# A change to a kernel

A Trainium2 kernel in raw Bass. Each change is traced through the code before it is run; then its result is given, and at the end why.

## The inputs

From the reference program:

~~~python
D_MODEL = 1024
BATCH = 1
SEQ = 128
DEPTH = 1
DEC_BATCH = 1
DEC_SEQ = 256
PAST_LEN = 128
GRID_W = 64
N_HEADS_A = 8
HEAD_DIM_A = 64
D_ATT = N_HEADS_A * HEAD_DIM_A
KH_MAX = 8
KW = 16
Q_BLOCK = 128
D_RNN = 512
N_RG_BLOCKS = 8
RG_BLOCK = D_RNN // N_RG_BLOCKS
CONV_W = 4
CONV_PAD = (2, 1)
RG_C = 8.0
N_EXPERTS = 64
TOP_K = 8
N_GROUPS = 8
TOPK_GROUP = 4
D_EXPERT = 256
D_SHARED = 256
ROUTED_SCALE = 2.5
N_MOD = 6
EPS = 1e-6
NEG = -1e30
D_IN = 3 * D_ATT + 2 * D_RNN + 2 * D_MODEL
SPLITS = (D_ATT, 2 * D_ATT, 3 * D_ATT, 3 * D_ATT + D_RNN, 3 * D_ATT + 2 * D_RNN, 3 * D_ATT + 2 * D_RNN + D_MODEL)
kernel_name = "hybrid_natten_rglru_moe_diffusion_step"
~~~

The reference program's inputs, by name, type and shape:

~~~text
x_prompt: float32 [1, 128, 1024]
x_sample: float32 [1, 256, 1024]
cache_k: float32 [1, 1, 128, 8, 64]
cache_v: float32 [1, 1, 128, 8, 64]
state_h_fwd: float32 [1, 1, 512]
state_h_bwd: float32 [1, 1, 512]
c: float32 [1, 1024]
c_ctx: float32 [1024]
norm1_g: float32 [1, 1024]
norm2_g: float32 [1, 1024]
final_g: float32 [1024]
w_ada: float32 [1, 1024, 6144]
b_ada: float32 [1, 6144]
w_in: float32 [1, 1024, 4608]
rpb: float32 [1, 8, 15, 31]
conv_w: float32 [1, 4, 512]
conv_b: float32 [1, 512]
rg_wa: float32 [1, 2, 8, 64, 64]
rg_ba: float32 [1, 2, 512]
rg_wx: float32 [1, 2, 8, 64, 64]
rg_bx: float32 [1, 2, 512]
rg_lam: float32 [1, 2, 512]
w_pa: float32 [1, 512, 1024]
w_pb: float32 [1, 512, 1024]
w_out: float32 [1, 1024, 1024]
w_router: float32 [1, 1024, 64]
b_router: float32 [1, 64]
w_gate_e: float32 [1, 64, 1024, 256]
w_up_e: float32 [1, 64, 1024, 256]
w_down_e: float32 [1, 64, 256, 1024]
w_gate_s: float32 [1, 1024, 256]
w_up_s: float32 [1, 1024, 256]
w_down_s: float32 [1, 256, 1024]
~~~

## The kernel

This version passes the check below. Parts that the changes do not touch are left out, as marked.

~~~python
from contextlib import ExitStack
import concourse.bass as bass
from concourse import mybir
F32 = mybir.dt.float32
BF16 = mybir.dt.bfloat16
I32 = mybir.dt.int32
F32R = mybir.dt.float32r
ALU = mybir.AluOpType
ACT = mybir.ActivationFunctionType
AX = mybir.AxisListType.X
P = 128
D = 1024
KD = D // P
NCTX, NLAT = 128, 256
NTOK = NCTX + NLAT
TT = NTOK // P
H, DH = 8, 64
DATT = H * DH
GW = 64
KH, KW = 8, 16
DRNN = 512
CT = DRNN // P
NE, TOPK, NG = 64, 8, 8
# ... lines 24 to 29 left out
CAP = P
HALF = P // 2
ORDER0, ORDER = "HHHHLLLLLL", "HLLHLHLLHL"
NGRP, EPG, BPG = 4, 16, 10
# ... lines 34 to 39 left out
NSIDE = 2 * NPASS_BLK
# ... lines 41 to 50 left out
CH = 256
# ... lines 52 to 57 left out
def hybrid_step(nc, x_prompt, x_sample, cache_k, cache_v, state_f, state_b, c, c_ctx,
# ... lines 59 to 63 left out
    with ctx:
        KB = 1024
        arena = ctx.enter_context(nc.sbuf_tensor("arena", [P, 207 * 256 + 160], F32))
        base = 16512
        def at(name, shape, kb, dt=F32):
            return nc.alloc_sbuf_tensor_at(name, shape, dt, offset=int(base + kb * KB))
        def sem(name):
            return ctx.enter_context(nc.semaphore(name))
        bank = [ctx.enter_context(nc.psum_tensor(f"bank{i}", [P, 512], F32)) for i in range(8)]
        x_sb = at("x_sb", [P, TT, D], 0)
# ... lines 74 to 121 left out
        EX = 44
# ... lines 123 to 128 left out
        h_lo = at("h_lo", [P, KD, NTOK], EX + 48, F32R)
        h_hi = at("h_hi", [P, KD, NTOK], 24, F32R)
        merged_lo = at("merged_lo", [P, KD, NTOK], EX + 48, F32R)
        merged_hi = at("merged_hi", [P, KD, NTOK], EX + 84.25, F32R)
        merged = at("merged", [P, KD, NTOK], EX + 48)
        h2_t = at("h2_t", [P, KD, NTOK], EX + 48)
# ... lines 135 to 138 left out
        v_sb = at("v_sb", [P, TT, DATT], EX + 84.125)
        ck_raw = at("ck_raw", [P, DATT], EX + 90.125)
        ck_t = at("ck_t", [P, 4, P], EX + 92.125)
        cv_sb = at("cv_sb", [P, DATT], EX + 94.125)
# ... lines 143 to 148 left out
        gate_i = at("gate_i", [P, 2, CT, RC], EX + 129.34375)
        gate_mix = at("gate_mix", [P, 2, D], 12)
# ... lines 151 to 157 stand in the diff
        oa_t = at("oa_t", [P, 4, NTOK], EX + 147.5)
        oa_lo = at("oa_lo", [P, 4, NTOK], EX + 147.5, F32R)
# ... lines 160 to 164 left out
        k_new = at("k_new", [P, DATT], 20)
# ... lines 166 to 182 left out
        a_t = at("a_t", [P, 2 * CAP], EX + 124)
        rank_tab = at("rank_tab", [P, NTAB, 2 * TT], EX + 125)
# ... lines 185 to 192 stand in the diff
        limit[0] = EX + 150.5
        w_router_sb = little("w_router_sb", [P, KD, NE])
        score = little("score", [P, TT, NE])
# ... lines 196 to 236 left out
        fill = little("fill", [P, NSIDE])
# ... lines 238 to 244 left out
        rpb_dram = nc.dram_tensor("rpb_dram", (7 * H, GW * P), F32, kind="Internal").ap()
        h2_dram = nc.dram_tensor("h2_dram", (NTOK, D), F32, kind="Internal").ap()
        y_dram = nc.dram_tensor("y_dram", (2 * NTOK, D), F32, kind="Internal").ap()
        in_order = (6, 7, 0, 1, 8, 9, 2, 3, 4, 5) + tuple(range(10, 18))
        pair = lambda j: [("ada", 8 + 2 * j), ("ada", 9 + 2 * j)]
        chunks = [("ada", i) for i in range(8)] + [("in", j) for j in in_order[:4]] + pair(0) + [("in", j) for j in in_order[4:6]]
        for j in range(1, 8):
            chunks += [("in", in_order[5 + j])] + pair(j)
        chunks += ([("in", j) for j in in_order[13:]] + [("pa", 0), ("pb", 0), ("pa", 1), ("pb", 1)]
                   + [("out", i) for i in range(4)])
        slot, ring_next = [], 2
        for kind, i in chunks:
            if kind == "ada":
                slot.append((0, 1, 2, 3, 4, 5, 0, 1)[i] if i < 8 else SLOTS + i % 2)
            else:
                slot.append(ring_next % SLOTS)
# ... lines 261 to 267 stand in the diff
                 "pa": ("merge_mm", 8 * i + 4), "pb": ("merge_mm", 8 * i + 8), "out": ("out_mm", 3 * (i + 1))}[kind] for kind, i in chunks]
        splits = [n for n, (kind, i) in enumerate(chunks) if kind != "ada" and (kind, i) != ("in", in_order[0])]
        split_no = {n: j for j, n in enumerate(splits)}
        arrival, so_far = [], [0] * (SLOTS + 2)
        for n, (kind, i) in enumerate(chunks):
            so_far[slot[n]] += 16
            arrival.append(so_far[slot[n]])
        S = {n: sem(n) for n in """added cond_loaded vec_loaded cache_loaded bias_loaded block_loaded
            late_loaded router_loaded rpb_loaded
            pool_step ident_made pick_made zero_filled consts mask_made tables_made
            sumsq1 rstd1 xhat1 xt1 sumsq2 rstd2 xhat2 xt2 sumsq3 rstd3
            cond_silu chunk_high chunk_ready ada_mm ada_row m_spread mod_copied h_ctx h_made h_high h_ready scale1_ready vec_mm vec_copied soft_step
            decay_ready w_mm w_evac ckt_mm ckt_evac kn_mm kn_evac kv_stored rpb_stored row_biased
            s_mm max_ready exp_done p_ready pt_mm pt_evac o_mm o_evac
# ... lines 282 to 288 stand in the diff
            at_mm a_ready y_ready x2_ready y_done out_stored""".split()}
        chunk_loaded = [sem(f"chunk_loaded{i}") for i in range(SLOTS + 2)]
# ... lines 291 to 297 left out
            def go(ins):
                count[0] += 1
                ins.then_inc(s, 1)
                eng.wait_ge(s, count[0])
# ... lines 302 to 345 left out
        def split_high(act, n):
# ... lines 347 to 350 left out
            act.activation(chunk_hi[j % HIGHS][:, :], chunk_raw[slot[n]][:, :], ACT.Copy).then_inc(S["chunk_high"], 1)
        def split_low(dve, n):
            j = split_no[n]
            dve.wait_ge(S["chunk_high"], j + 1)
            dve.tensor_tensor(chunk_lo[slot[n]][:, :], chunk_raw[slot[n]][:, :], chunk_hi[j % HIGHS][:, :].bitcast(F32),
                              ALU.subtract).then_inc(S["chunk_ready"], 1)
# ... lines 357 to 367 left out
        def _(sp):
            def load_weights(n):
                kind, i = chunks[n]
                dst, loaded = chunk_raw[slot[n]], chunk_loaded[slot[n]]
                if before_in_slot[n] is not None:
                    sp.wait_ge(S[used[before_in_slot[n]][0]], used[before_in_slot[n]][1])
                cols = slice(i * CH, (i + 1) * CH)
                by_k = dst[:, :].rearrange("p (k n) -> p k n", k=KD)
                if kind == "ada":
                    a, h, r = i // 4, i // 2 % 2, i % 2
# ... lines 378 to 383 stand in the diff
                    w = w_pa if kind == "pa" else w_pb
# ... lines 385 to 391 stand in the diff
            for n in range(len(chunks)):
                load_weights(n)
            def load_gu(x, group, e):
                k, y = slot_of(x, group is None), earlier(x, group is None)
                if group is None:
                    if y is not None:
                        sp.wait_ge(S["gu_used"], y + 1)
                    elif k == RING - 1:
                        sp.wait_ge(S["sh_mm"], TT)
                else:
                    sp.wait_ge(S["gu_used"], group * EPG + (y + 1))
                    sp.sem_inc(S["sp_turn"], 1)
# ... lines 404 to 406 left out
            def load_dn(x, group, e):
                k, y = slot_of(x, group is None), earlier(x, group is None)
                if group is None:
                    if y is not None:
                        sp.wait_ge(S["dn_used"], y + 1)
                else:
                    sp.wait_ge(S["dn_used"], group * EPG + (y + 1))
                    sp.sem_inc(S["sp_turn"], 1)
                sp.dma_start(dn[k][:, :], w_down_e[0, e].rearrange("a (p k) n -> (a p) (k n)", k=2)).then_inc(dn_ready[k], 16)
            def expert_at(n):
                return bass.ds(sp.value_load(seq_expert[0:1, n], min_val=0, max_val=NE - 1), 1)
            sp.wait_ge(S["o_evac"], NSTEP)
            for g, w in enumerate((w_gate_s, w_up_s)):
                sp.dma_start(shared_gu[:, 2048 * g:2048 * g + 2048], w[0].rearrange("(p k) n -> p (k n)", k=KD)).then_inc(S["shared_loaded"], 16)
            sp.wait_ge(S["out_mm"], 12)
            for n, x in enumerate(FIRST_FOUR):
                if n == FIXED - 1:
                    sp.wait_ge(S["sides_mm"], 1)
                    sp.wait_ge(S["h2_stored"], 16 * TT)
                load_gu(x, None, slice(n, n + 1))
                load_dn(x, None, slice(n, n + 1))
            sp.wait_ge(S["passes_ready"], 1)
            passes = sp.value_load(more_i[0:1, 0:1], min_val=0, max_val=MAXPASS - 1) + 1
            late = []
            for u in range(BPG):
                now = [(x, expert_at(slice(x, x + 1))) for x in turns[True][u] if x not in FIRST_FOUR]
                for n, (x, e) in enumerate(now):
                    load_gu(x, None, e)
                    if x == FIXED:
                        sp.dma_start(shared_dn[:, :], w_down_s[0].rearrange("(p k) n -> p (k n)", k=2)).then_inc(S["shared_loaded"], 16)
# ... lines 437 to 461 left out
        def _(pool):
            go = link(pool, S["pool_step"])
            go(pool.memset(ident[:, :], 0.0))
            pool.affine_select(out=ident[:, :], in_=ident[:, :], compare_op=ALU.not_equal, fill=1.0, base=0,
                               pattern=[[-1, P]], channel_multiplier=1).then_inc(S["ident_made"], 1)
# ... lines 467 to 477 left out
            for r in range(2):
                rows = slice(GW * r, GW * r + GW)
                low = col_mask[rows, 0:GW - KW]
                go(pool.affine_select(out=low, in_=low, compare_op=ALU.is_ge, fill=-BIG, base=KW // 2,
                                      pattern=[[1, GW - KW]], channel_multiplier=-1))
                high = col_mask[rows, KW:GW]
                ins = pool.affine_select(out=high, in_=high, compare_op=ALU.is_ge, fill=-BIG, base=KW // 2 - 1 - KW,
                                         pattern=[[-1, GW - KW]], channel_multiplier=1)
# ... lines 486 to 499 left out
            for q in range(NQ):
                go(pool.affine_select(out=fold[:, :], in_=fold[:, :], compare_op=ALU.not_equal, fill=1.0, base=-QW * q,
                                      pattern=[[-1, 2]], channel_multiplier=1))
            go(pool.affine_select(out=fold[:, :], in_=fold[:, :], compare_op=ALU.not_equal, fill=1.0, base=-2,
                                  pattern=[[0, 2]], channel_multiplier=1))
# ... lines 505 to 525 left out
            for a in range(4, 6):
                pool.wait_ge(S["ada_row"], 2 * a + 2)
                if a == 5:
                    pool.wait_ge(S["row_biased"], 16)
# ... lines 530 to 542 stand in the diff
            pool.dma_start(y_dram.rearrange("(t p) d -> p t d", p=P), zeros[:, :].unsqueeze(1).to_broadcast([P, 2 * TT, D])
                           ).then_inc(S["b_zero"], 16)
            go(pool.memset(order_f[:, :], 1.0))
            go(pool.affine_select(out=order_f[:, :], in_=order_f[:, :], compare_op=ALU.is_gt, fill=0.0, base=0,
                                  pattern=[[1, P]], channel_multiplier=-1))
            go(pool.affine_select(out=order_f[:, :], in_=order_f[:, :], compare_op=ALU.not_equal, fill=MARK, base=0,
                                  pattern=[[-1, P]], channel_multiplier=1))
            pool.tensor_copy(order_b[:, :], order_f[:, :]).then_inc(S["tables_made"], 1)
            pool.memset(group_score[:, :, 8:16], LOWEST).then_inc(S["tables_made"], 1)
            def count(out, pattern, base, channel=0):
# ... lines 553 to 560 left out
            pool.tensor_tensor(key_col_bias[:, :], key_col_bias[:, :], fixed_col[:, :], ALU.add).then_inc(S["tables_made"], 1)
# ... lines 562 to 566 left out
            side = lambda ap: ap[:, 2 * BPG:NSIDE].rearrange("p (g u h) -> p g u h", u=BPG // 2, h=2)
# ... lines 568 to 573 left out
            count(side(side_rank)[:, :, 4, :], [[6, late // 8], [1, 2]], HEAVY + EPG - FIXED + 4).then_inc(S["tables_made"], 1)
# ... lines 575 to 579 left out
            count(seq(seq_rank)[:, :, 6:8], [[6, late // 8], [1, 2]], HEAVY + EPG - FIXED + 4).then_inc(S["tables_made"], 1)
            count(expert_no[:, :], [[0, 1]], 0, 1).then_inc(S["tables_made"], 1)
            count(slot_no[:, :], [[1, HALF]], 0).then_inc(S["tables_made"], 1)
# ... lines 583 to 600 left out
            pool.affine_select(out=row_off[:, :], in_=row_off[:, :], compare_op=ALU.is_ge, fill=float(EMPTY + NTOK), base=HALF - 1,
                               pattern=[[0, 1]], channel_multiplier=-1).then_inc(S["tables_made"], 1)
# ... lines 603 to 606 left out
            pool.memset(rank_tab[:, NBLK:NTAB, :], -1.0).then_inc(S["tables_made"], 1)
            pool.wait_ge(S["h2_stored"], 16 * TT)
            pool.wait_ge(S["b_zero"], 16)
            def gather(i, u):
                pool.wait_ge(S["idx_ready"], 2 * i + 2)
                pool.sem_inc(S["pool_turn"], 1)
# ... lines 613 to 615 left out
            def scatter(i, u, first=False):
                pool.wait_ge(S["y_ready"], i + 1)
                if not first:
                    pool.sem_inc(S["pool_turn"], 1)
                if not (isinstance(i, int) and i == 0):
                    pool.wait_ge(S["added"], 16 * i)
                pool.sem_inc(S["pool_turn"], 1)
                pool.indirect_dma_start(y_dram[:, :],
                                        bass.IndirectOffsetOnAxis(ap=slot_row[:, u % UN:u % UN + 1], axis=0),
                                        y_sb[u % 2][:, :], None, bounds_check=2 * NTOK - 1,
                                        oob_is_err=False, compute_op=ALU.add).then_inc(S["added"], 16)
# ... lines 627 to 635 left out
            pool.wait_ge(S["passes_ready"], 1)
# ... lines 637 to 640 left out
            for s in gathered:
                pool.wait_ge(s, passes * (NPASS_BLK // 2 * 16) + 16)
                pool.sem_inc(S["pool_turn"], 1)
            rms(2, S["sumsq3"])
        @block.scalar
        def _(act):
# ... lines 647 to 651 left out
            def squares(n, junk, signal):
                for t in range(TT):
# ... lines 654 to 660 stand in the diff
            act.wait_ge(S["cond_loaded"], 80)
            act.wait_ge(S["zero_filled"], 1)
# ... lines 663 to 665 left out
            for half in range(2):
                for k in range(4 * half, 4 * half + 4):
# ... lines 668 to 670 left out
            for half in range(2):
                act.wait_ge(S["h_ctx"], half + 1)
                act.wait_ge(S["h_made"], half + 1)
                ks = slice(4 * half, 4 * half + 4)
                act.activation(h_hi[:, ks, :], h_t[:, ks, :], ACT.Copy).then_inc(S["h_high"], 1)
            split_high(act, number[("in", in_order[1])])
            split_high(act, number[("in", in_order[2])])
# ... lines 678 to 681 left out
            act.activation(softplus[:, :], abs_lam[:, :], ACT.Ln, bias=one[:, 0:1]).then_inc(S["soft_step"], 1)
            def evacuate(n):
# ... lines 684 to 695 stand in the diff
                        act.wait_ge(S["zero_filled"], 6)
                    act.activation(xr_pad[:, t, 2:2 + NCTX], src[:, 0:NCTX], ACT.Copy)
                    ins = act.activation(xr_pad[:, t, LAT0 + 2:LAT0 + 2 + NLAT], src[:, NCTX:NTOK], ACT.Copy)
                elif j < 10:
                    ins = act.activation(yg[:, 2 * (j - 8) + m, :], src[:, 0:NTOK], ACT.Copy)
                elif j < 14:
                    ins = act.activation(ga[:, 2 * (j - 10) + m, :], src[:, 0:NTOK], ACT.Tanh, scale=0.5)
                else:
                    ins = act.activation(gb[:, 2 * (j - 14) + m, :], src[:, 0:NTOK], ACT.Tanh, scale=0.5)
                ins.then_inc(S["w_evac"], 1)
            def split_after(i):
                split_high(act, number[("in", in_order[i + 2])])
            def grow(n, dst, by):
                for t in range(CT * (n % 2), CT * (n % 2) + CT):
                    act.activation(dst[:, t // CT, t % CT, :], gate_r[:, t // CT, t % CT, :], ACT.Exp, scale=by[:, t:t + 1],
                                   bias=by[:, t:t + 1]).then_inc(S["e2_done" if dst is gate_e else "a_done"], 1)
            def spread_copy(i, dst, scale):
                for n in range(4):
                    act.wait_ge(S["bc_mm"], 4 * i + n + 1)
                    act.activation(dst[:, n // 2, 512 * (n % 2):512 * (n % 2) + 512], bank[(4, 0)[i] + n % 2][:, :],
                                   ACT.Copy, scale=scale).then_inc(S["bc_evac"], 1)
# ... lines 717 to 723 left out
            for n in range(16):
                kind, d, t = n // 8, n // CT % 2, n % CT
                act.wait_ge(S["gates_mm"], n + 1)
                j = kind * 8 + d * CT + t
                act.activation((gate_r, gate_i)[kind][:, d, t, :], bank[(0, 1, 4, 5)[n % 4]][:, 0:RC], ACT.Tanh, scale=0.5,
                               bias=half_b[:, j:j + 1]).then_inc(S["gates_tanh"], 1)
            act.wait_ge(S["gates_tanh"], 16)
# ... lines 731 to 748 left out
            evacuate(12)
            act.wait_ge(S["w_evac"], 12)
            act.activation(yg[:, :, :], yg[:, :, :], ACT.Gelu_apprx_tanh).then_inc(S["gelu_done"], 1)
            evacuate(13)
            split_after(6)
            evacuate(14)
            evacuate(15)
            split_after(7)
            act.wait_ge(S["ckt_mm"], 1)
# ... lines 758 to 767 stand in the diff
            act.wait_ge(S["kn_evac"], 1)
            act.wait_ge(S["w_evac"], FIRST_G)
            act.dma_start(new_k[0, 0].rearrange("s h d -> s (h d)"), k_new[:, :]).then_inc(S["kv_stored"], 16)
            act.dma_start(new_v[0, 0].rearrange("s h d -> s (h d)"), v_sb[:, 0, :]).then_inc(S["kv_stored"], 16)
            act.wait_ge(S["ob_ready"], 1)
            for r in range(2):
                src = bass.AP(rpb_dram.tensor, (1 - r) * H * GW * P + P // 2 - 1, [[P - 1, GW], [GW * P, 6 * H], [1, GW]])
                act.dma_start(bias_sb[GW * r:GW * r + GW, :, :, :].rearrange("p s h c -> p (s h) c"), src).then_inc(S["bias_loaded"], 16)
            evacuated = FIRST_G
            for s in range(NSTEP + 1):
# ... lines 778 to 790 left out
                if s:
                    q, t = unit(s - 1)
                    act.wait_ge(S["o_mm"], s)
                    act.activation(oa_t[:, q, t * P:(t + 1) * P], bank[6 + (s - 1) % 2][:, 0:P], ACT.Copy).then_inc(S["o_evac"], 1)
                    if t == 2:
                        act.wait_ge(S["o_evac"], s)
                        act.activation(oa_hi[:, q, :], oa_t[:, q, :], ACT.Copy).then_inc(S["oa_high"], 1)
# ... lines 798 to 806 left out
                if s == 1:
                    act.activation(ob_hi[:, :, :], ob_t[:, :, :], ACT.Copy).then_inc(S["ob_high"], 1)
            split_high(act, number[("pa", 1)])
            for m in range(KD):
# ... lines 811 to 813 left out
                act.activation(merged_hi[:, m, :], merged[:, m, :], ACT.Copy).then_inc(S["merged_high"], 1)
# ... lines 815 to 819 left out
            act.activation(h_last_rows[:, :], bank[6][0:8, 0:P], ACT.Copy).then_inc(S["hl_copied"], 1)
# ... lines 821 to 826 left out
            act.dma_start(w_router_sb[:, :, :], w_router[0].rearrange("(p k) n -> p k n", k=KD)).then_inc(S["router_loaded"], 16)
            for n in range(number[("out", 2)], number[("out", 3)] + 1):
# ... lines 829 to 835 stand in the diff
            for t in range(TT):
                cond = int(t > 0)
                act.wait_ge(S["xt2"], 2 * t + 2)
                for k in range(4, KD):
                    ins = act.activation(h2_t[:, k, t * P:(t + 1) * P], bank[4 + (2 * t + 1) % 4][:, (k % 4) * P:(k % 4 + 1) * P],
# ... lines 841 to 854 stand in the diff
                act.wait_ge(S["h2r_evac"], 2 * t + 2)
                act.dma_start(h2_dram[t * P:(t + 1) * P, :], h2_row[:, t, :]).then_inc(S["h2_stored"], 16)
# ... lines 857 to 861 left out
            def shared_out(t):
# ... lines 863 to 865 left out
                for half in range(2):
                    act.activation(shared_sb[:, 512 * half:512 * half + 512], bank[5 + half][:, :],
                                   ACT.Copy).then_inc(S["shd_evac"], 1)
            act.wait_ge(S["rank_mm"], 1)
            act.activation(rank_et[:, :], bank[1][0:NE, 0:NTOK], ACT.Copy).then_inc(S["sides_evac"], 1)
# ... lines 871 to 873 left out
            act.activation(gate_et[:, :], bank[6][0:NE, 0:NTOK], ACT.Copy).then_inc(S["sides_evac"], 1)
            shared_silu(1)
            shared_silu(2)
            act.wait_ge(S["passes_ready"], 1)
            passes = act.value_load(more_i[0:1, 0:1], min_val=0, max_val=MAXPASS - 1) + 1
            act.wait_ge(S["h2_stored"], 16 * TT)
            def x_copy(i):
                act.wait_ge(S["xgt_mm"], i + 1)
                act.activation(x_t[:, 0:512], bank[0][:, :], ACT.Copy).then_inc(S["x_first"], 1)
# ... lines 883 to 915 left out
        def _(pe):
# ... lines 917 to 920 left out
            def three_products(out, left, right, start, stop):
                pe.matmul(out, left[1], right[0], start=start, stop=False)
                pe.matmul(out, left[0], right[1], start=False, stop=False)
                return pe.matmul(out, left[0], right[0], start=False, stop=stop)
            pe.wait_ge(S["ident_made"], 1)
            for t in range(TT):
                pe.wait_ge(S["xhat1"], t + 1)
                for k in range(KD):
                    dst = bank[k // 4][:, (k % 4) * P:(k % 4 + 1) * P] if t == 0 else \
# ... lines 930 to 969 left out
            def project(n, ks=range(KD)):
                j, m = project_of[n]
                if n >= 2 and ks[0] == 0:
                    pe.wait_ge(S["w_evac"], n - 1)
                out = bank[2 + n % 2]
                if j == in_order[0]:
                    c = number[("in", j)]
                    if n == 0:
                        pe.wait_ge(chunk_loaded[slot[c]], arrival[c])
                    for k in ks:
                        if n == 0 and k % 4 == 0:
                            pe.wait_ge(S["h_ctx"], k // 4 + 1)
                            pe.wait_ge(S["h_made"], k // 4 + 1)
                        mm = pe.matmul(out[:, 0:NTOK], chunk_raw[slot[c]][:, k * CH + m * P:k * CH + (m + 1) * P], h_t[:, k, :],
# ... lines 984 to 992 stand in the diff
                        pe.wait_ge(S["h_ready"], 2)
                    for k in ks:
                        mm = three_products(out[:, 0:NTOK], [a[:, k * CH + m * P:k * CH + (m + 1) * P] for a in w],
                                            [a[:, k, :] for a in (h_hi, h_lo)], k == 0, k == KD - 1)
                if k == KD - 1:
                    mm.then_inc(S["w_mm"], 1)
            for n in range(6):
                project(n)
# ... lines 1001 to 1003 left out
            for n in range(16):
                kind, d, t = n // 8, n // CT % 2, n % CT
                if n >= 4:
                    pe.wait_ge(S["gates_tanh"], n - 3)
# ... lines 1008 to 1023 left out
            project(14)
            project(15)
            modulate(4, 1)
            pe.wait_ge(S["gates_tanh"], 16)
            pe.wait_ge(S["cache_loaded"], 32)
            for m in range(4):
                mm = pe.transpose(bank[0][:, m * P:(m + 1) * P], ck_raw[:, m * P:(m + 1) * P], ident[:, :])
            mm.then_inc(S["ckt_mm"], 1)
            pe.wait_ge(S["w_evac"], 16)
# ... lines 1033 to 1042 stand in the diff
            pe.wait_ge(S["ada_row"], NADA // 2)
            def scores(s):
                q, t = unit(s)
# ... lines 1046 to 1064 left out
            def values(s):
# ... lines 1066 to 1069 left out
                vs = [v_sb[:, 0, :]] if t == 0 else [v_sb[:, 1, :], v_sb[:, 2, :], cv_sb[:, :]]
# ... lines 1071 to 1075 left out
                mm.then_inc(S["o_mm"], 1)
            def project_parts(lo, hi):
                for n in range(lo // KD, (hi + KD - 1) // KD):
                    project(FIRST_G + n, range(max(lo - n * KD, 0), min(hi - n * KD, KD)))
            pe.wait_ge(S["ckt_evac"], 1)
            pe.wait_ge(S["kn_evac"], 1)
            for s in range(NSTEP):
                lo, hi = parts_through(s - 1) if s else 0, parts_through(s)
                held = 4 if s == NSTEP - 1 else 0
                scores(s)
                if s:
# ... lines 1087 to 1094 left out
            for i in range(2):
                for b, (kind, o) in enumerate((("pa", (oa_hi, oa_lo)), ("pb", (ob_hi, ob_lo)))):
# ... lines 1097 to 1099 left out
                    for m in range(4):
                        if i:
                            pe.wait_ge(S["merge_gated"], 4 * b + m + 1)
                        for k in range(4):
# ... lines 1104 to 1106 left out
                            mm = three_products(bank[4 * b + m][:, 0:NTOK], [a[:, at_m:at_m + P] for a in w],
# ... lines 1108 to 1113 left out
            pe.transpose(bank[6][0:8, 0:P], h_last[:, :], ident[:, :]).then_inc(S["hl_mm"], 1)
            pe.wait_ge(S["bc_evac"], 8)
# ... lines 1116 to 1129 stand in the diff
                for half in range(2):
                    n = 2 * t + half
                    if n >= 4:
                        pe.wait_ge(S["h2_act" if half else "h2_ready"], 1)
                    if n == 2:
                        pe.wait_ge(S["hl_copied"], 1)
                    for j in range(4):
# ... lines 1137 to 1165 stand in the diff
                    mm = pe.transpose(bank[6 + n % 2][:, j * P:(j + 1) * P], h2_t[:, 4 * half + j, t * P:(t + 1) * P], ident[:, :])
                mm.then_inc(S["h2r_mm"], 1)
            def shared_gate_up(t, ks):
                wide = shared_gu[:, :].rearrange("p (g k n) -> p g k n", g=2, n=FE)
                for k in ks:
                    mm = pe.matmul(bank[2 + t % 2][:, :].rearrange("p (g n) -> p g n", g=2), h2_t[:, k, t * P:(t + 1) * P],
# ... lines 1172 to 1199 left out
            pe.wait_ge(S["chosen_ready"], 1)
            pe.wait_ge(S["tables_made"], 3)
            pe.wait_ge(S["score_done"], 1)
# ... lines 1203 to 1210 left out
            mm.then_inc(S["rank_mm"], 1)
# ... lines 1212 to 1256 left out
            def gate_up(u, b, first):
# ... lines 1258 to 1260 left out
                for k in range(KD):
                    for x in experts:
                        at_x = rows_of(x, experts)
                        cols = slice(k * CAP + at_x.start, k * CAP + at_x.stop)
# ... lines 1265 to 1269 left out
            def down(u, b, first):
# ... lines 1271 to 1277 left out
                for half in range(2):
                    for k in range(2):
                        for x in experts:
                            at_x = rows_of(x, experts)
                            cols = slice(k * CAP + at_x.start, k * CAP + at_x.stop)
# ... lines 1283 to 1336 left out
        def _(dve):
# ... lines 1338 to 1372 left out
            for half in range(2):
                ks = slice(4 * half, 4 * half + 4)
# ... lines 1375 to 1436 left out
            for lo, hi, at_tok in ((0, NCTX, 0), (LAT0, RC, NCTX)):
                dst = ob_t[:, :, at_tok:at_tok + hi - lo]
# ... lines 1439 to 1446 left out
            for s in range(NSTEP + 1):
# ... lines 1448 to 1454 left out
                if s < NSTEP:
# ... lines 1456 to 1474 left out
                    for e in range(2):
                        dve.wait_ge(S["exp_done"], 2 * s + e + 1)
                        go(dve.reciprocal(row_inv[:, e:e + 1], row_sum[:, e:e + 1]))
                        dve.tensor_scalar(e_sb[:, e, 0:n], e_sb[:, e, 0:n], row_inv[:, e:e + 1], None, ALU.mult).then_inc(S["p_ready"], 1)
# ... lines 1479 to 1491 left out
            def merged_low(m):
                dve.wait_ge(S["merged_high"], m + 1)
                dve.tensor_tensor(merged_lo[:, m, :], merged[:, m, :], merged_hi[:, m, :].bitcast(F32),
                                  ALU.subtract).then_inc(S["merged_ready"], 1)
            for i in range(2):
                for m in range(4):
                    dve.wait_ge(S["merge_mm"], 8 * i + m + 1)
                    g = ga[:, 4 * i + m, :]
                    dve.scalar_tensor_tensor(g, g, 1.0, bank[m][:, 0:NTOK], ALU.add, ALU.mult).then_inc(S["merge_gated"], 1)
                split_low(dve, number[("out", 0)] if i else number[("pa", 1)])
                for m in range(4):
                    dve.wait_ge(S["merge_mm"], 8 * i + m + 5)
                    g = gb[:, 4 * i + m, :]
                    dve.scalar_tensor_tensor(g, g, 1.0, bank[4 + m][:, 0:NTOK], ALU.add, ALU.mult).then_inc(S["merge_gated"], 1)
                    dve.wait_ge(S["merge_gated"], 8 * i + m + 5)
                    at_m = 4 * i + m
                    dve.tensor_tensor(merged[:, at_m, :], ga[:, at_m, :], gb[:, at_m, :], ALU.add).then_inc(S["merge_done"], 1)
# ... lines 1509 to 1513 left out
            split_low(dve, number[("out", 1)])
            def scale_rows(t):
                cond = int(t > 0)
                dve.wait_ge(S["xt2"], 2 * t + 1)
                for k in range(4):
                    ins = dve.tensor_scalar(h2_t[:, k, t * P:(t + 1) * P], bank[4 + 2 * t % 4][:, k * P:(k + 1) * P],
                                            scale2[:, k, cond:cond + 1], mod_t[:, 3, k, cond:cond + 1], ALU.mult, ALU.add)
                ins.then_inc(S["h2_ready"], 1)
            def normalise2(t):
# ... lines 1523 to 1542 stand in the diff
            scale_rows(2)
            dve.wait_ge(S["tables_made"], 3)
            dve.wait_ge(S["late_loaded"], 32)
            dve.wait_ge(S["score_done"], 1)
            go(dve.tensor_tensor(biased[:, :, :], score[:, :, :], router_b[:, :].unsqueeze(1).to_broadcast([P, TT, NE]), ALU.add))
# ... lines 1548 to 1572 left out
            dve.tensor_copy(chosen_b[:, :, :], chosen[:, :, :]).then_inc(S["chosen_ready"], 1)
# ... lines 1574 to 1580 left out
            dve.wait_ge(S["tables_made"], TABLES)
            dve.wait_ge(S["rank_mm"], 1)
# ... lines 1583 to 1758 left out
~~~

## The check

Each version is built for the chip and then run in the instruction-level simulator with its race detector on. The run must end, and the outputs must be finite and agree with the reference within bounds. A version can fail by a data race, a semaphore race, a deadlock, NaN or inf, wrong values, a read of memory that it has not written, or a refusal by the build. The simulator fills memory that was never written with NaN and refuses most reads of bytes that still belong to an earlier tile.

## Change 1, to the kernel above

~~~diff
--- before.py
+++ after.py
@@ -151,7 +151,7 @@
         xr_pad = at("xr_pad", [P, CT, RC + 3], EX + 105.125)
         yg = at("yg", [P, CT, NTOK], EX + 111.25)
         ga = at("ga", [P, KD, NTOK], EX + 117.25)
-        gated = at("gated", [P, 4, CH], EX + 120)
+        gated = at("gated", [P, 2, 512], EX + 120)
         gb = at("gb", [P, KD, NTOK], EX + 129.25)
         xc = at("xc", [P, CT, RC], EX + 141.4375)
         ob_t = at("ob_t", [P, CT, NTOK], EX + 141.4375)
@@ -185,8 +185,6 @@
         row_tab = at("row_tab", [P, NTAB, TT, 8], EX + 129, BF16)
         onehot = [at(f"onehot{i}", [P, TT, P], EX + 136.75 + 0.75 * i, BF16) for i in range(2)]
         gate_et = at("gate_et", [NE, NTOK], EX + 120)
-        score_pair = at("score_pair", [P, NTOK], EX + 120)
-        pair_fold = at("pair_fold", [P, NE], EX + 116)
         rank_et = at("rank_et", [NE, NTOK], EX + 121.5)
         load_et = at("load_et", [NE, P], EX + 123)
         place[0] = EX + 138.25
@@ -261,7 +259,8 @@
                 ring_next += 1
         before_in_slot = [max((m for m in range(n) if slot[m] == slot[n]), default=None) for n in range(len(chunks))]
         number = {c: n for n, c in enumerate(chunks)}
-        project_of = [(j, m) for j in in_order for m in range(TT if j in (4, 5) else 2)]
+        project_of = [(j, m) for j in in_order for m in range({4: 1, 5: TT}.get(j, 2))]
+        VALUE_BANK = (2, 3, 5)
         through = {j: n + 1 for n, (j, m) in enumerate(project_of)}
         NPROJ, FIRST_G = len(project_of), through[5]
         used = [{"ada": ("ada_mm", i + 1), "in": ("w_mm", through.get(i, 0) if kind == "in" else 0),
@@ -282,7 +281,7 @@
             conv_done gates_mm gates_tanh e2_done e2_capped root_done a_done gelu_done ob_ready
             hl_ready hl_mm hl_copied hl_stored
             oa_high ob_high oa_ready ob_split merged_high merged_ready h2_act merge_mm merge_gated merge_done bc_mm bc_evac out_mm out_done h2_ready h2r_mm h2r_evac h2_stored
-            scale2_ready router_mm pair_copied score_done chosen_ready rank_mm passes_ready tables_ready
+            scale2_ready router_mm score_done chosen_ready rank_mm passes_ready tables_ready
             gates_made sides_mm sides_evac picks_made sorted_mm gu_used dn_used b_zero
             sh_mm sh_silu sh_act sh_at_mm sh_at shd_mm shd_evac shared_loaded early_mm
             dve_step pool_turn sp_turn num_step onehot_ready idx_mm idx_ready xgt_mm x_first x_second silu_done act_ready
@@ -378,6 +377,10 @@
                     at_c = D * MODS[a] + 512 * h
                     sp.dma_start(dst[:, :].rearrange("p (k n) -> p k n", k=NQ),
                                  w_ada[0].rearrange("(p k) n -> p k n", k=KD)[:, NQ * r:NQ * r + NQ, at_c:at_c + 512]).then_inc(loaded, 16)
+                elif kind == "in" and i in (4, 5):
+                    at_c = 2 * DATT
+                    sp.dma_start(dst[:, :].rearrange("p (k n) -> p k n", k=4),
+                                 w_in[0].rearrange("(p k) n -> p k n", k=KD)[:, 4 * (i - 4):4 * (i - 4) + 4, at_c:at_c + DATT]).then_inc(loaded, 16)
                 elif kind == "in":
                     sp.dma_start(by_k, w_in[0].rearrange("(p k) n -> p k n", k=KD)[:, :, cols]).then_inc(loaded, 16)
                 elif kind in ("pa", "pb"):
@@ -385,7 +388,9 @@
                     sp.dma_start(dst[:, :].rearrange("p (k n) -> p k n", k=4),
                                  w[0].rearrange("(k p) n -> p k n", p=P)[:, :, 512 * i:512 * i + 512]).then_inc(loaded, 16)
                 else:
-                    sp.dma_start(by_k, w_out[0].rearrange("(k p) n -> p k n", p=P)[:, :, cols]).then_inc(loaded, 16)
+                    at_k, at_c = 4 * (i % 2), 512 * (i // 2)
+                    sp.dma_start(dst[:, :].rearrange("p (k n) -> p k n", k=4),
+                                 w_out[0].rearrange("(k p) n -> p k n", p=P)[:, at_k:at_k + 4, at_c:at_c + 512]).then_inc(loaded, 16)
             for t in range(TT):
                 src = x_prompt[0] if t == 0 else x_sample[0, (t - 1) * P:t * P, :]
                 sp.dma_start(x_sb[:, t, :], src).then_inc(rows_loaded[t], 16)
@@ -530,13 +535,6 @@
                 pool.dma_start(m_row[a % 2][2:3, :], b_ada[0:1, D * MODS[a]:D * MODS[a] + D]).then_inc(S["row_biased"], 16)
             pool.wait_ge(S["merge_done"], KD)
             pool.wait_ge(S["merge_mm"], 2 * KD)
-            go(pool.memset(pair_fold[:, :], 0.0))
-            for side in range(2):
-                ins = pool.affine_select(out=pair_fold[:, :], in_=pair_fold[:, :], compare_op=ALU.not_equal, fill=1.0,
-                                         base=-NE * side, pattern=[[-1, NE]], channel_multiplier=1)
-                if side == 0:
-                    go(ins)
-            go(ins)
             pool.memset(ones_b[:, :], 1.0).then_inc(S["tables_made"], 1)
             pool.memset(zeros[:, :], 0.0).then_inc(S["zero_filled"], 1)
             pool.wait_ge(S["zero_filled"], 7)
@@ -654,7 +652,7 @@
                     if n == 0:
                         act.wait_ge(rows_loaded[t], 16)
                     else:
-                        act.wait_ge(S["out_done"], 10 + t)
+                        act.wait_ge(S["out_done"], TT + t + 1)
                     act.activation(junk[:, t, :], x_sb[:, t, :], ACT.Square,
                                    accum_out=sumsq[:, n, t:t + 1]).then_inc(signal, 1)
             squares(0, xhat, S["sumsq1"])
@@ -684,12 +682,15 @@
                 act.wait_ge(S["w_mm"], n + 1)
                 src = bank[2 + n % 2]
                 j, m = project_of[n]
+                if j == 4:
+                    act.sem_inc(S["w_evac"], 1)
+                    return
                 if j < 2:
                     ins = act.activation(q_t[:, 2 * j + m, :], src[:, 0:NTOK], ACT.Copy, scale=DH ** -0.5)
                 elif j < 4:
                     ins = act.activation(k_t[:, 2 * (j - 2) + m, :], src[:, 0:NTOK], ACT.Copy)
                 elif j < 6:
-                    ins = act.activation(v_sb[:, m, CH * (j - 4):CH * (j - 4) + CH], src[:, 0:CH], ACT.Copy)
+                    ins = act.activation(v_sb[:, m, :], bank[VALUE_BANK[m]][:, :], ACT.Copy)
                 elif j < 8:
                     t = 2 * (j - 6) + m
                     if t == 0:
@@ -758,10 +759,9 @@
             act.activation(ck_t[:, :, :].rearrange("p m s -> p (m s)"), bank[0][:, :], ACT.Copy).then_inc(S["ckt_evac"], 1)
             act.wait_ge(S["kn_mm"], 1)
             act.activation(k_new[:, :], bank[1][:, :], ACT.Copy).then_inc(S["kn_evac"], 1)
-            for n in range(16, 19):
-                evacuate(n)
+            evacuate(16)
             split_after(8)
-            for n in range(19, 22):
+            for n in range(17, 20):
                 evacuate(n)
             split_after(9)
             spread_copy(0, gate_mix, 0.5)
@@ -829,7 +829,7 @@
                 split_high(act, n)
             act.activation(fold_junk[:, :], quarter[:, 0:1], ACT.Sigmoid)
             for t in range(TT):
-                act.wait_ge(S["out_done"], 10 + t)
+                act.wait_ge(S["out_done"], TT + t + 1)
                 act.activation(xhat2[:, t, :], x_sb[:, t, :], ACT.Square, scale=D ** -0.5,
                                accum_out=sumsq[:, 1, t:t + 1]).then_inc(S["sumsq2"], 1)
             act.wait_ge(S["scale2_ready"], 1)
@@ -841,14 +841,11 @@
                                          ACT.Identity, scale=scale2[:, k, cond:cond + 1], bias=mod_t[:, 3, k, cond:cond + 1])
                 ins.then_inc(S["h2_act"], 1)
             act.wait_ge(S["router_mm"], 1)
-            act.activation(score_pair[:, :], bank[0][:, 0:NTOK], ACT.Copy).then_inc(S["pair_copied"], 1)
+            act.activation(score[:, :, :].rearrange("p t e -> p (t e)"), bank[0][:, 0:TT * NE],
+                           ACT.Sigmoid).then_inc(S["score_done"], 1)
             for t in range(TT):
                 for half in range(2):
                     n = 2 * t + half
-                    if n == 1:
-                        act.wait_ge(S["router_mm"], 2)
-                        act.activation(score[:, :, :].rearrange("p t e -> p (t e)"), bank[1][:, 0:TT * NE],
-                                       ACT.Sigmoid).then_inc(S["score_done"], 1)
                     act.wait_ge(S["h2r_mm"], n + 1)
                     act.activation(h2_row[:, t, 512 * half:512 * half + 512], bank[6 + n % 2][:, :],
                                    ACT.Copy).then_inc(S["h2r_evac"], 1)
@@ -984,9 +981,15 @@
                                        start=(k == 0), stop=(k == KD - 1))
                 elif j in (4, 5):
                     w = arrived("in", j)
-                    for k in ks:
-                        mm = three_products(out[:, 0:CH], [a[:, k, m * P:(m + 1) * P] for a in (h_hi, h_lo)],
-                                            [a[:, k * CH:(k + 1) * CH] for a in w], k == 0, k == KD - 1)
+                    if j == 4:
+                        pe.wait_ge(S["w_evac"], n)
+                        pe.wait_ge(S["gates_tanh"], 16)
+                    for t in range(TT) if j == 4 else (m,):
+                        for k4 in range(4):
+                            k = 4 * (j - 4) + k4
+                            mm = three_products(bank[VALUE_BANK[t]][:, :], [a[:, k, t * P:(t + 1) * P] for a in (h_hi, h_lo)],
+                                                [a[:, k4 * DATT:(k4 + 1) * DATT] for a in w], k == 0, k == KD - 1)
+                    k = KD - 1
                 else:
                     w = arrived("in", j)
                     if n == 2:
@@ -1033,10 +1036,9 @@
             for m in range(4):
                 mm = pe.transpose(bank[1][:, m * P:(m + 1) * P], k_t[:, m, 0:NCTX], ident[:, :])
             mm.then_inc(S["kn_mm"], 1)
-            for n in range(16, 19):
-                project(n)
+            project(16)
             modulate(5, 0)
-            for n in range(19, 22):
+            for n in range(17, 20):
                 project(n)
             modulate(5, 1)
             spread(0)
@@ -1116,14 +1118,15 @@
             for c in range(4):
                 w = arrived("out", c)
                 for t in range(TT):
-                    n = 3 * c + t
-                    if n >= 4:
-                        pe.wait_ge(S["out_done"], n - 3)
-                    for k in range(KD):
-                        if n == 0:
-                            pe.wait_ge(S["merged_ready"], k + 1)
-                        mm = three_products(bank[n % 4][:, 0:CH], [a[:, k, t * P:(t + 1) * P] for a in (merged_hi, merged_lo)],
-                                            [a[:, k * CH:(k + 1) * CH] for a in w], k == 0, k == KD - 1)
+                    if c == 2 and t:
+                        pe.wait_ge(S["out_done"], t)
+                    out = bank[t] if c < 2 else bank[(3, 0, 1)[t]]
+                    for j in range(4):
+                        kk = 4 * (c % 2) + j
+                        if c < 2 and t == 0:
+                            pe.wait_ge(S["merged_ready"], kk + 1)
+                        mm = three_products(out[:, :], [a[:, kk, t * P:(t + 1) * P] for a in (merged_hi, merged_lo)],
+                                            [a[:, j * 512:(j + 1) * 512] for a in w], kk == 0, kk == KD - 1)
                     mm.then_inc(S["out_mm"], 1)
             def turn_rows2(t):
                 pe.wait_ge(S["xhat2"], t + 1)
@@ -1137,29 +1140,21 @@
                         k = 4 * half + j
                         mm = pe.transpose(bank[4 + n % 4][:, j * P:(j + 1) * P], xhat2[:, t, k:D:KD], ident[:, :])
                     mm.then_inc(S["xt2"], 1)
-            def route():
-                pe.wait_ge(S["h2_ready"], TT)
-                pe.wait_ge(S["h2_act"], TT)
-                for j in range(KD // 2):
-                    for side in range(2):
-                        kk = KD // 2 * side + j
-                        mm = pe.matmul(bank[0][NE * side:NE * side + NE, 0:NTOK], w_router_sb[:, kk, :], h2_t[:, kk, :],
-                                       start=(j == 0), stop=(j == KD // 2 - 1))
-                mm.then_inc(S["router_mm"], 1)
-            def add_sides():
-                pe.wait_ge(S["pair_copied"], 1)
-                pe.wait_ge(S["tables_made"], 1)
-                for t in range(TT):
-                    mm = pe.matmul(bank[1][:, t * NE:(t + 1) * NE], score_pair[:, t * P:(t + 1) * P], pair_fold[:, :], start=True, stop=True)
-                mm.then_inc(S["router_mm"], 1)
+            def route(t):
+                pe.wait_ge(S["h2_ready"], t + 1)
+                pe.wait_ge(S["h2_act"], t + 1)
+                for k in range(KD):
+                    mm = pe.matmul(bank[0][:, t * NE:(t + 1) * NE], h2_t[:, k, t * P:(t + 1) * P], w_router_sb[:, k, :],
+                                   start=(k == 0), stop=(k == KD - 1))
+                return mm
             for t in range(TT):
                 turn_rows2(t)
             pe.wait_ge(S["router_loaded"], 16)
-            route()
+            route(0)
+            route(1)
+            route(2).then_inc(S["router_mm"], 1)
             for n in range(6):
                 t, half = divmod(n, 2)
-                if n == 2:
-                    add_sides()
                 if n >= 2:
                     pe.wait_ge(S["h2r_evac"], n - 1)
                 for j in range(4):
@@ -1523,20 +1518,20 @@
                 dve.wait_ge(S["rstd2"], t + 1)
                 normalise(1, t, xhat2, S["xhat2"])
             dve.wait_ge(S["bc_evac"], 4)
-            for n in range(12):
-                c, t = divmod(n, 3)
-                cols = slice(CH * c, CH * c + CH)
-                dve.wait_ge(S["out_mm"], n + 1)
-                go(dve.tensor_tensor(gated[:, n % 4, :], bank[n % 4][:, 0:CH], gate_mix[:, int(t > 0), cols], ALU.mult))
-                dve.tensor_tensor(x_sb[:, t, cols], x_sb[:, t, cols], gated[:, n % 4, :], ALU.add).then_inc(S["out_done"], 1)
-                if t == 2 and c < 2:
-                    split_low(dve, number[("out", 2 + c)])
-                if n == 5:
+            split_low(dve, number[("out", 2)])
+            for n in range(2 * TT):
+                half, t = divmod(n, TT)
+                cols = slice(512 * half, 512 * half + 512)
+                dve.wait_ge(S["out_mm"], TT * (2 * half + 1) + t + 1)
+                go(dve.tensor_tensor(gated[:, n % 2, :], bank[t if half == 0 else (3, 0, 1)[t]][:, :], gate_mix[:, int(t > 0), cols], ALU.mult))
+                dve.tensor_tensor(x_sb[:, t, cols], x_sb[:, t, cols], gated[:, n % 2, :], ALU.add).then_inc(S["out_done"], 1)
+                if n == TT - 1:
+                    split_low(dve, number[("out", 3)])
                     dve.wait_ge(S["mod_copied"], 4)
                     scales(scale2, 4, g2_sb)
                     dve.engine_nop().then_inc(S["scale2_ready"], 1)
-                if n >= 10:
-                    normalise2(n - 10)
+                if n >= 2 * TT - 2:
+                    normalise2(n - (2 * TT - 2))
             scale_rows(0)
             normalise2(2)
             scale_rows(1)
~~~

### Trace

**1. Diff in order.**
- `gated` becomes [P,2,512], still 4 KiB at EX+120. `score_pair` and `pair_fold` go.
- `project_of` gives j=4 one entry and j=5 three. `VALUE_BANK = (2, 3, 5)` is new. `pair_copied` goes.
- SP loads value chunks 4 and 5, and the out chunks, as 4 k-slices by 512 columns.
- Pool drops the `pair_fold` build.
- Both `out_done` waits on ACT become TT+t+1.
- `evacuate`: j=4 only increments `w_evac`; j=5 copies 512 columns from banks 2, 3, 5.
- Evacuations 16..21 become 16..19. The sigmoid reads bank 0 directly.
- PE `project` holds three value accumulations across two chunks.
- PE out products use banks 0,1,2 and then 3,0,1.
- `route` is done per token tile in bank 0; `add_sides` goes.
- The DVE output loop has six trips instead of twelve.

**2. Numbering.** The first eight j of `in_order` take n=0..15. Then n=16 is j=4, n=17,18,19 are j=5, and `through[5]` gives FIRST_G=20. Both 20 and the old 22 are even, so the later `bank[2 + n % 2]` parity is unchanged. `used` gives chunk 4 w_mm 17 and chunk 5 w_mm 20.

**3. Value layout.** Each load fills 4*512=2048 columns. `k4 * DATT` reads the same blocks, with k=4*(j-4)+k4 against h slice k. n=16 runs k=0..3 for t=0,1,2 with start only at k=0. n=17..19 run k=4..7 with stop at 7. The assignment `k = KD - 1` makes the final `if` increment w_mm once per call. The outputs are [128,512] fp32, exactly one bank. The algebra is right.

**4. Could the sequencer-only `act.sem_inc(S["w_evac"], 1)` overtake earlier evacuations?** PE executes `pe.wait_ge(S["w_evac"], n)` with n=16 before the first value product, and ACT waits w_mm 17 before its increment. All sixteen earlier increments have therefore landed. project(17) waits 16, project(18) waits 17, project(19) waits 18. No circular wait appears: n=17 needs only bank 2 to have been held since n=16, and evacuation 17 reads that bank alone.

**5. Entry to banks 2, 3, 5.** w_evac 16 frees banks 2 and 3. `pe.wait_ge(S["gates_tanh"], 16)` covers the gate reader of bank 5. The body of `modulate` is left out, so its banks are not shown.

**6. Exit from banks 2 and 3.** project(20) writes bank 2 after w_evac 19, which includes evacuation 17. project(21) writes bank 3 after w_evac 20, which includes evacuation 18. Both are ordered.

**7. Exit from bank 5.** project(19), m=2, completes bank 5 and raises w_mm to 20. ACT then runs `act.activation(v_sb[:, m, :], bank[VALUE_BANK[m]][:, :], ACT.Copy)` and raises w_evac to 20. PE continues with `modulate(5, 1)` and `spread(0)`. The consumer `bank[(4, 0)[i] + n % 2]` with i=0 shows that spread(0) puts product n=0 in bank 4 and n=1 in bank 5. What makes that bank 5 write wait for evacuation 19? The ACT order (evacuate(19), split_after(9), spread_copy(0)) orders only ACT. The first bank 5 spread product precedes any `bc_evac` that could guard it as a reuse.

**8. Other possible orders for step 7.** In the kernel before the change, the last printed use of bank 5 ahead of spread(0) was the gates, covered by gates_tanh 16, so spread(0) had no need of w_evac. The printed wait after it, `pe.wait_ge(S["ada_row"], NADA // 2)`, comes too late and does not name the value evacuation. The row that spread(0) consumes comes through Pool's bias DMA, whose printed wait is `ada_row` at 2a+2, with no link to w_evac. Chunk loads depend on PE's w_mm and ada_mm. A chunk_high after evacuation 19 exists, but no printed PE wait before spread(0) uses it. The body of `spread` is left out; the printed diff adds no wait there. The Trainium skill's PSUM page says TensorE writing a bank and quadrant while ScalarE reads it is a collision, and that it must be semaphore-guarded. Time spent in modulate(5,1) is not a guard.

**9. Output products.** c=0 and c=1 accumulate columns 0..511 in banks 0,1,2; c=2 and c=3 accumulate 512..1023 in banks 3,0,1. Start is kk=0 and stop is kk=7. c=2,t=1 waits out_done 1, so DVE has read bank 0; t=2 waits out_done 2 for bank 1. c=3 continues the same groups. t=0 of c=0 now waits only merged_ready 4 before t=1 and t=2 write banks 1 and 2. Could bank 2 still hold merge data? The earlier PE transpose into bank 6 replaces merge output m=2 of side b=1, which DVE gates after banks 0..3. Its guarding lines are left out, so the printed text neither closes nor breaks this.

**10. DVE loop.** Half 0 waits out_mm 4,5,6 and half 1 waits 10,11,12, matching c=1 and c=3. split_low of out 2 precedes the loop, while PE's c=0 and c=1 need nothing from the loop. split_low of out 3 comes after n=2, before PE needs c=3. PE's waits for out_done 1 and 2 are met by n=0 and n=1. No cycle is found. `gated[n % 2]` is reused after the intervening `go` wait on the same strict-FIFO engine, so the earlier add has passed.

**11. Row completion.** Row t is final at out_done 3+t+1, which is the new ACT wait. normalise2 runs for 0 and 1 at n=4 and 5, then 2 afterwards, so the old cadence holds.

**12. Router.** `route(t)` waits h2_ready and h2_act t+1, and h2_ready comes after DVE's loop, so bank 0 is free. Each group finishes before the next start flag, so clearing bits does no damage to finished data. The output is [128,64] per tile; ACT waits router_mm 1 and reads 192 columns. Operands are fp32 SBUF, with PSUM output, and are legal.

**13. Removed waits.** pair_copied and tables_made 1 served only `add_sides`. DVE still waits tables_made 3 and score_done. No printed reader of the removed buffers remains.

**14. Weighing.** Arithmetic, layouts and counts agree. The one unclosed place is bank 5 between evacuate(19) on ACT and spread(0) on PE, where printed code provides no order. An unseen wait inside `spread` could still close it. The forecast is a PSUM data race there, with moderate confidence.

Verdict before the run: it fails with a data race (chance of passing: 42 in 100).

### Result

The version failed with a data race.

~~~text
PsumBankConflict: PSUM bank conflict (core 0): PE WRITE(bank5) and the earlier Activation READ(bank5) both use PSUM bank 5, partitions 0-31, and nothing orders them: the earlier instruction is Activation instruction #90 and engine PE is only synchronized with Activation instructions through #88.
Prior Instruction I-1872 : ACT Activation wait:S[w_mm]>=20 out=[dt.float32@v_sb_111_set+1024:[[1536, 128], [1, 512]]] in=[dt.float32@bank5_set:[[512, 128], [1, 512]], 0, 1, 0] func=ActivationFunctionType.Copy  update:S[w_evac]++1
Current Instruction I-3218 :  PE Matmult out=[dt.float32@bank5_set:[[512, 128], [1, 512]]] in=[dt.float32@m_row0_135_set+512:[[1024, 128], [1, 512]], dt.float32@pick_55_set:[[256, 128], [1, 128]]] start_tensor_calc=True stop_tensor_calc=True tile_size=(128, 128) tile_position=(0, 0)  update:S[bc_mm]++1
~~~

## Trying a fix

Step 7 found it. The reader, Activation instruction #90, is evacuate(19) of `bank5`, with `w_mm` at 20; the PE write raising `bc_mm` is `spread(0)`, synchronized only through #88. PE needs `w_evac` at `FIRST_G` = 20 before it; waiting there leaves `modulate(5, 1)` free.

~~~diff
--- before.py
+++ after.py
@@ -1042,4 +1042,5 @@
                 project(n)
             modulate(5, 1)
+            pe.wait_ge(S["w_evac"], FIRST_G)
             spread(0)
             pe.wait_ge(S["ada_row"], NADA // 2)
~~~

Evacuation 19 makes `w_evac` 20 when its read completes, so bank 5 is free before `spread(0)`. ACT raises that count before `split_after(9)` and `spread_copy(0)`, so the wait adds no cycle. Banks 2 and 3 already have waits of 19 and 20. The remaining risk is a hidden second fault: left-out users of bank 0 after `route`, or left-out waits on the reduced `out_done` count. Passing is more likely than not. Chance of passing: 80 in 100.

The patched version passed the check.

The pass confirms that bank 5 lacked only this order in the simulator; the patched version was not run on a chip. The patch cures the fault. It stands before the whole of `spread(0)`, so the bank 4 product also waits for the last value copy, an overlap given up; `modulate(5, 1)` may still overlap it. The pass found no fault behind the forecast's doubts about left-out lines.

## Why change 1 failed

The deciding rule is in the PSUM page of the Trainium skill: TensorE writes and ScalarE reads of one bank and quadrant need a semaphore. Before the change, values used only banks 2 and 3, and the PE wait for `gates_tanh` 16 covered the gate reads of bank 5, so `spread(0)` needed no `w_evac` wait.

On a chip (not run), overlap raises `PSUM_COLLISION` and can corrupt the read. An earlier PE write would destroy values not yet copied. Whether the intervening work happens to hide this is timing.

The trace in hindsight. The forecast was right, and step 7 decided it. The recounts hold: 16 projections before j=4, FIRST_G 20 against 22 before, `out_done` 4, 5, 6 for complete rows. Steps 5 and 8 rested on the left-out bodies of `modulate` and `spread`. The result settles that neither supplied the missing order. Step 9 left bank 2's earlier merge reader open. The patched version keeps that output code, so its check closes that doubt for the simulator only.

To carry over. When a PSUM result moves to another bank, find the accesses that other engines make to the same quadrants of that bank before and after the moved ones, and name the wait, or chain of waits, that orders each pair. Waits that protected the old bank's reuse do not follow the data.
